# A change to a kernel

A Trainium2 kernel in Tile for eight cores. Each change is traced through the code before it is run; then its result is given, and at the end why.

## The inputs

From the reference program:

~~~python
D_MODEL = 2048
BATCH = 1
SEQ = 256
DEPTH = 1
GLA_HEADS = 4
GLA_DK = D_MODEL // 16
GLA_DV = D_MODEL // 8
GLA_GATE_RANK = 16
GLA_GATE_TAU = 16.0
GLA_CHUNK = 64
CONV_WIDTH = 4
NSA_HEADS = 8
NSA_KV_HEADS = 2
NSA_GROUP = NSA_HEADS // NSA_KV_HEADS
NSA_HEAD_DIM = 128
CMP_BLOCK = 32
CMP_STRIDE = 16
CMP_HIDDEN = 128
SEL_BLOCK = 64
SEL_TOPK = 16
WINDOW = 512
Q_BLOCK = 128
D_FF = -(-8 * D_MODEL // (3 * 256)) * 256
EPS = 1e-6
NEG = -1e30
GLA_QK = GLA_HEADS * GLA_DK
GLA_VW = GLA_HEADS * GLA_DV
GLA_QKV = 2 * GLA_QK + GLA_VW
NSA_QW = NSA_HEADS * NSA_HEAD_DIM
NSA_KVW = NSA_KV_HEADS * NSA_HEAD_DIM
MIX_WIDTH = GLA_VW + NSA_QW
PROJ_SIZES = (GLA_QKV, GLA_GATE_RANK, GLA_VW, NSA_QW, NSA_KVW, NSA_KVW, NSA_KVW, NSA_KVW, NSA_KVW, NSA_KVW, 3 * NSA_HEADS)
PROJ_WIDTH = sum(PROJ_SIZES)
kernel_name = 'hybrid_gla_nsa_block'
_drawn_inputs = setup_float32
def setup_float32(seed: int = 0) -> dict:
    key = jax.random.key(0)
    ks = jax.random.split(key, 22)
    def dense(k, shape, fan_in):
        return jax.random.normal(k, shape, jnp.float32) * fan_in ** -0.5
    def gain(k, d):
        return 1.0 + 0.02 * jax.random.normal(k, (DEPTH, d), jnp.float32)
    dh = NSA_HEAD_DIM
    return {
        'x': jax.random.normal(ks[0], (BATCH, SEQ, D_MODEL), jnp.float32),
        'attn_norm_g': gain(ks[1], D_MODEL),
        'w_in': dense(ks[2], (DEPTH, D_MODEL, PROJ_WIDTH), D_MODEL),
        'gla_conv_w': dense(ks[3], (DEPTH, CONV_WIDTH, GLA_QKV), CONV_WIDTH),
        'gla_gate_w2': dense(ks[4], (DEPTH, GLA_GATE_RANK, GLA_QK), GLA_GATE_RANK),
        'gla_gate_b': 0.02 * jax.random.normal(ks[5], (DEPTH, GLA_QK), jnp.float32),
        'gla_norm_g': gain(ks[6], GLA_DV),
        'nsa_q_norm_g': gain(ks[7], dh),
        'nsa_kc_norm_g': gain(ks[8], dh),
        'nsa_ks_norm_g': gain(ks[9], dh),
        'nsa_kw_norm_g': gain(ks[10], dh),
        'cmp_k_pos': 0.1 * jax.random.normal(ks[11], (DEPTH, CMP_BLOCK, dh), jnp.float32),
        'cmp_k_w1': dense(ks[12], (DEPTH, CMP_BLOCK * dh, CMP_HIDDEN), CMP_BLOCK * dh),
        'cmp_k_w2': dense(ks[13], (DEPTH, CMP_HIDDEN, dh), CMP_HIDDEN),
        'cmp_v_pos': 0.1 * jax.random.normal(ks[14], (DEPTH, CMP_BLOCK, dh), jnp.float32),
        'cmp_v_w1': dense(ks[15], (DEPTH, CMP_BLOCK * dh, CMP_HIDDEN), CMP_BLOCK * dh),
        'cmp_v_w2': dense(ks[16], (DEPTH, CMP_HIDDEN, dh), CMP_HIDDEN),
        'w_out': dense(ks[17], (DEPTH, MIX_WIDTH, D_MODEL), MIX_WIDTH),
        'ffn_norm_g': gain(ks[18], D_MODEL),
        'w_gate': dense(ks[19], (DEPTH, D_MODEL, D_FF), D_MODEL),
        'w_up': dense(ks[20], (DEPTH, D_MODEL, D_FF), D_MODEL),
        'w_down': dense(ks[21], (DEPTH, D_FF, D_MODEL), D_FF),
    }
def setup_float32(seed=0):
    import zlib
    import numpy as np
    out = dict(_drawn_inputs(seed))
    spreads = {}
    factors = {'attn_norm_g': 4.508,
     'gla_gate_w2': 4.034,
     'gla_gate_b': 187.674,
     'gla_norm_g': 6.426,
     'nsa_q_norm_g': 8.0,
     'nsa_kc_norm_g': 200.0,
     'nsa_ks_norm_g': 8.0,
     'nsa_kw_norm_g': 8.0,
     'cmp_k_pos': 8.0,
     'ffn_norm_g': 13.061,
     'cmp_v_pos': 8.0}
    for name, (base, spread) in spreads.items():
        noise = np.random.default_rng([zlib.crc32(name.encode()), seed]).standard_normal(out[name].shape)
        drawn = base * np.exp(spread * noise) if base else spread * noise
        out[name] = __import__('jax').numpy.asarray(drawn.astype(out[name].dtype))
    for name, factor in factors.items():
        out[name] = (out[name] * factor).astype(out[name].dtype)
    return out
def setup_inputs():
    return {k: jnp.asarray(v).astype(jnp.bfloat16) for k, v in setup_float32(0).items()}
~~~

## The kernel

This version passes the check below. Parts that the changes do not touch are left out, as marked.

~~~python
from contextlib import ExitStack
import concourse.bass as bass
from concourse import mybir
from concourse.masks import make_identity
F32 = mybir.dt.float32
F16 = mybir.dt.float16
BF = mybir.dt.bfloat16
A = mybir.ActivationFunctionType
OP = mybir.AluOpType
AX = mybir.AxisListType
ALL8 = ("core_a", "core_b", "hbm")
GROUPS = [list(range(8))]
EPS = 1e-6
NEG = -1e30
FF = 704
CHUNKS = ((0, 384), (384, 320))
def input_shard_spec():
    return {
        "w_out": (None, None, ALL8),
        "w_gate": (None, None, ALL8),
        "w_up": (None, None, ALL8),
# ... lines 22 to 24 left out
def kernel(tc, ins, outs):
    nc = tc.nc
    out = outs[0]
    x = ins["x"][0]
    w_in = ins["w_in"][0]
    pid = nc.partition_id()
    with (
        tc.tile_pool(name="sb", bufs=1) as sb,
        ExitStack() as early,
        tc.manual_schedule(engines={mybir.EngineType.SP, mybir.EngineType.PE}),
        tc.tile_pool(name="ps", bufs=8, space=bass.MemoryType.PSUM) as pp,
    ):
        def bank(shape, dtype=F32, name="bk"):
# ... lines 38 to 45 stand in the diff
        recv_m = [sb.tile([128, 8, 256], BF, name=f"recv_m{i}") for i in range(2)]
        send_g = [sb.tile([128, 129], F32, name=f"send_g{i}") for i in range(2)]
        recv_g = [sb.tile([128, 8, 129], F32, name=f"recv_g{i}") for i in range(2)]
        recvs = [recv_kv, recv_h, *recv_d, *recv_m, *recv_g]
        h32 = [sb.tile([128, 256], F32, name=f"h32{i}") for i in range(2)]
        rf = [sb.tile([128, 1], F32, name=f"rf{i}") for i in range(2)]
        rowT = sb.tile([128, 18], F32, name="rowT")
        wo = sb.tile([128, 16, 256], BF, name="wo")
        xm = sb.tile([128, 2, 256], BF, name="xm")
        wg = sb.tile([128, 16, FF], BF, name="wg")
        wu = sb.tile([128, 16, FF], BF, name="wu")
        id_bf = sb.tile([128, 128], BF, name="id_bf")
        id_f = sb.tile([128, 128], F32, name="id_f")
        ones_bf = sb.tile([128, 1], BF, name="ones_bf")
        hTs = [sb.tile([128, 2, 128], F32, name=f"hT{i}") for i in range(2)]
        sqhs = [sb.tile([128, 2, 128], BF, name=f"sqh{i}") for i in range(2)]
        mhalf = sb.tile([128, 4], F32, name="mhalf")
        ea = early.enter_context(tc.tile_pool(name="ea", bufs=1))
        wk = early.enter_context(tc.tile_pool(name="wk", bufs=2))
        xt = ea.tile([128, 2, 2048], BF, name="xt")
        for i in range(2):
            nc.sync.dma_start(out=xt[:, i, :], in_=x[i * 128:(i + 1) * 128, :])
        rows = ea.tile([18, 128], BF, name="rows")
        nc.scalar.dma_start(out=rows[0:16, :], in_=ins["attn_norm_g"][0].rearrange("(k p) -> k p", p=128))
        nc.scalar.dma_start(out=rows[16:18, :], in_=ins["ffn_norm_g"][0].rearrange("(k p) -> k p", p=128))
        make_identity(nc, id_bf[:])
        id_h = ea.tile([128, 128], F16, name="id_h")
# ... lines 73 to 91 stand in the diff
                in_=w_in[:, src0].rearrange("(k p) n -> p k n", p=128),
            )
        def rsqrt_mean(dst, src, n):
# ... lines 95 to 100 stand in the diff
        for i in range(2):
# ... lines 102 to 122 stand in the diff
                    )
                else:
                    for a in range(4):
                        k = 4 * kk + a
                        nc.scalar.activation(nT[:, k, i * 128:(i + 1) * 128], pb[:, a, :], A.Copy, scale=rowT[:, k:k + 1])
        def proj_T(dst, c0, m):
            for k in range(16):
                nc.tensor.matmul(dst, w[:, k, c0:c0 + m], nT[:, k, :], start=k == 0, stop=k == 15)
        def proj(dst, i, c0, n):
            for k in range(16):
                nc.tensor.matmul(dst, nT[:, k, i * 128:(i + 1) * 128], w[:, k, c0:c0 + n], start=k == 0, stop=k == 15)
        with tc.collective(replica_groups=GROUPS, shared_outs=[r[:] for r in recvs], sems=6) as cc:
            s_kv, s_h, s_m0, s_m1, s_g0, s_g1 = cc.sems
            s_m, s_g = (s_m0, s_m1), (s_g0, s_g1)
            def gather(s, dst, src):
                n = cc.remote_dma_broadcast_einops(dst[:], src[:], remote_sem=s, repeat="R p f -> S p R f")
                cc.wait_inc(s, n, acquire=[dst[:]])
            def scatter(s, dst, src):
                n = cc.remote_dma_broadcast_einops(dst[:], src[:], remote_sem=s, rearrange="R P S F -> S P R F")
                cc.wait_inc(s, n, acquire=[dst[:]])
            with tc.If(pid < 4) as arm:
                h = nc.s_assert_within(pid, 0, 3, skip_runtime_bounds_check_because="this arm runs on cores 0 to 3 only")
                gather(s_kv, recv_d[0], send_d)
                gather(s_h, recv_d[1], send_d)
                load_cols(0, 256, bass.ds(h * 256 + 2064, 256))
                load_cols(256, 16, slice(2048, 2064))
                load_cols(272, 128, bass.ds(h * 128 + 512, 128))
                gw2 = ea.tile([16, 128], BF, name="gw2")
                nc.sync.dma_start(out=gw2[:], in_=ins["gla_gate_w2"][0][:, bass.ds(h * 128, 128)])
                rows2 = ea.tile([17, 128], BF, name="rows2")
                cw = ins["gla_conv_w"][0]
                for c, c0 in enumerate((h * 128, h * 128 + 512, h * 256 + 1024, h * 256 + 1152)):
                    nc.sync.dma_start(out=rows2[4 * c:4 * c + 4, :], in_=cw[:, bass.ds(c0, 128)])
                nc.sync.dma_start(out=rows2[16:17, :], in_=ins["gla_gate_b"][0:1, bass.ds(h * 128, 128)])
                load_cols(400, 128, bass.ds(h * 128, 128))
# ... lines 158 to 163 stand in the diff
                    out=tri[:], in_=tri[:], pattern=[[1, 128]], compare_op=OP.is_ge, fill=0.0, base=0, channel_multiplier=-1
                )
                st = ea.tile([128, 384], BF, name="st")
                nc.gpsimd.memset(st[:], 0.0)
                ke = ea.tile([128, 8, 256], BF, name="ke")
                nc.gpsimd.memset(ke[:], 0.0)
                kx = ea.tile([128, 8, 256], BF, name="kx")
                row2T = ea.tile([128, 17], F32, name="row2T")
                lrT = ea.tile([16, 256], F16, name="lrT")
                lr = ea.tile([128, 2, 16], F16, name="lr")
                uq = [ea.tile([128, 256], F16, name=f"uq{c}") for c in range(4)]
                diag = ea.tile([128, 16, 128], F16, name="diag")
# ... lines 176 to 179 left out
                pog = [bank([128, 272]) for _ in range(2)]
# ... lines 181 to 183 left out
                p2 = bank([128, 17], BF)
                nc.tensor.transpose(p2[:], rows2[:], id_bf[0:17, 0:17])
                nc.vector.tensor_copy(row2T[:], p2[:])
                def project(c, c0):
                    pq = bank([128, 256])
                    proj_T(pq[:], c0, 128)
                    nc.vector.tensor_copy(uq[c][:], pq[:])
                def conv_silu(c):
                    for t in range(4):
                        jj = 4 * c + t
                        nc.gpsimd.tensor_scalar(diag[:, jj, :], id_h[:], row2T[:, jj:jj + 1], None, OP.mult)
                    pv = bank([128, 256])
# ... lines 196 to 198 left out
                    th = wk.tile([128, 256], F32, name="th")
                    nc.scalar.activation(th[:], pv[:], A.Tanh, scale=0.5)
                    nc.vector.scalar_tensor_tensor(qk[:, c, :], th[:], 1.0, pv[:], OP.add, OP.mult)
                plr = bank([16, 256], F16)
                for i in range(2):
                    nc.tensor.transpose(plr[:, i * 128:(i + 1) * 128], lr[:, i, :], id_h[:])
                nc.vector.tensor_copy(lrT[:], plr[:])
                project(1, 272)
                pz = bank([128, 256])
                nc.tensor.matmul(pz[:], gw2[:], lrT[:], start=True, stop=True)
                za = wk.tile([128, 256], F32, name="za")
                zm = wk.tile([128, 256], F32, name="zm")
                nc.scalar.activation(za[:], pz[:], A.Abs, bias=row2T[:, 16:17])
                nc.vector.tensor_scalar(zm[:], pz[:], row2T[:, 16:17], 0.0, OP.add, OP.min)
                nc.scalar.activation(za[:], za[:], A.Exp, scale=-1.0)
                nc.scalar.activation(za[:], za[:], A.Ln, bias=1.0)
                nc.vector.tensor_tensor_scan(Bc[:], zm[:], za[:], 0.0, OP.add, OP.subtract)
                refs = wk.tile([128, 8], F32, name="refs")
                nc.vector.tensor_scalar(refs[:], Bc[:, 15::32], 1.0 / 16, None, OP.mult)
                qx = wk.tile([128, 256], F32, name="qx")
                bq = wk.tile([128, 256], F32, name="bq")
# ... lines 220 to 225 left out
                for r in range(8):
                    n = 32 * (r + 1)
                    nc.scalar.activation(kx[:, r, 0:n], Bc[:, 0:n], A.Exp, scale=-1.0 / 16, bias=refs[:, r:r + 1])
                nc.scalar.activation(qx[:], bq[:], A.Exp, scale=1.0 / 16)
                nc.vector.tensor_scalar(qx[:], qx[:], 1e30, 128 ** -0.5 / 8, OP.min, OP.mult)
                project(0, 400)
                conv_silu(1)
                for r in range(8):
                    n = 32 * (r + 1)
                    nc.vector.scalar_tensor_tensor(
                        ke[:, r, 0:n], kx[:, r, 0:n], 1e30, qk[:, 1, 0:n], OP.min, OP.mult
# ... lines 237 to 239 left out
                nc.vector.tensor_tensor(qt[:], qx[:], qk[:, 0, :], OP.mult)
                project(3, 656)
                conv_silu(2)
                pst = bank([128, 384])
# ... lines 244 to 250 left out
                nc.scalar.copy(st[:, 128:256], pst[:, 128:256])
                nc.vector.copy_predicated(st[:, 256:384], tri[:].bitcast(mybir.dt.uint32), pst[:, 256:384])
                sgs = []
                for i in range(2):
                    sg = wk.tile([128, 256], F32, name="sg")
                    nc.scalar.activation(sg[:], pog[i][:, 0:256], A.Tanh, scale=0.5)
                    nc.vector.scalar_tensor_tensor(sg[:], sg[:], 1.0, pog[i][:, 0:256], OP.add, OP.mult)
                    nc.vector.scalar_tensor_tensor(sg[:], sg[:], 0.5, gnb[:], OP.mult, OP.mult)
                    sgs.append(sg)
                conv_silu(3)
                pvs = [bank([128, 256], BF) for _ in range(2)]
                for c in range(2):
                    for i in range(2):
                        nc.tensor.transpose(pvs[i][:, c * 128:(c + 1) * 128], qk[:, 2 + c, i * 128:(i + 1) * 128], id_bf[:])
# ... lines 265 to 267 left out
                for i in range(2):
                    po = bank([128, 256])
# ... lines 270 to 274 left out
                    jk = wk.tile([128, 256], F32, name="jk")
                    rs = wk.tile([128, 1], F32, name="rs")
                    nc.scalar.activation(jk[:], po[:], A.Square, scale=1.0 / 16, accum_out=rs[:])
                    rsqrt_mean(rs[:], rs[:], 1)
                    mx = wk.tile([128, 256], BF, name="mx")
                    nc.vector.scalar_tensor_tensor(mx[:], po[:], rs[:], sgs[i][:], OP.mult, OP.mult)
                    mxs.append(mx)
                for i in range(2):
                    pm = bank([128, 256], BF)
                    for c in range(2):
                        nc.tensor.transpose(pm[:, c * 128:(c + 1) * 128], mxs[i][:, c * 128:(c + 1) * 128], id_bf[:])
# ... lines 286 to 320 stand in the diff
                    out=mcaus[:], in_=mcaus[:], pattern=[[-1, 128]], compare_op=OP.is_ge, fill=NEG, base=0, channel_multiplier=1
                )
                mcmp = ea.tile([128, 2, 2, 15], BF, name="mcmp")
                nc.gpsimd.memset(mcmp[:], 0.0)
                nc.gpsimd.affine_select(
                    out=mcmp[:], in_=mcmp[:], pattern=[[128, 2], [0, 2], [-16, 15]], compare_op=OP.is_ge, fill=NEG, base=-31,
                    channel_multiplier=1,
                )
                valid = ea.tile([128, 2], F32, name="valid")
                nc.gpsimd.memset(valid[:], 1.0)
# ... lines 331 to 414 stand in the diff
                    S = 128 * (i + 1)
                    ps_ = bank([128, 2, S])
                    for a in range(2):
                        nc.tensor.matmul(ps_[:, a, :], qT[:, i, hh, :], kT[:, a, 0:S], start=True, stop=False)
# ... lines 419 to 453 stand in the diff
                    ppt = bank([128, 2, S], BF)
                    for a in range(2):
                        for s in range(i + 1):
                            nc.tensor.transpose(
                                ppt[:, a, s * 128:(s + 1) * 128], prs[i, hh][:, a, s * 128:(s + 1) * 128], id_bf[:]
                            )
                    prT = ea.tile([128, 2, S], BF, name=f"prT{i}{hh}")
                    if n % 2:
                        nc.scalar.copy(prT[:], ppt[:])
# ... lines 463 to 473 stand in the diff
                sc = wk.tile([128, 2, 2, 15], F32, name="sc")
                mx4 = wk.tile([128, 4], F32, name="mx4")
# ... lines 476 to 482 stand in the diff
                nc.vector.tensor_reduce(sm4[:], sc4, AX.X, OP.add)
                nc.vector.reciprocal(sm4[:], sm4[:])
                nc.vector.tensor_tensor(
                    sm4[:].rearrange("p (i h) -> p i h", h=2), sm4[:].rearrange("p (i h) -> p i h", h=2), gate3[:, :, 0::3], OP.mult
                )
                nc.vector.tensor_tensor(pcb[:], sc4, sm4[:].unsqueeze(2).to_broadcast([128, 4, 15]), OP.mult)
                poms = {}
                for i, hh in units:
                    po = poms[i, hh] = bank([128, 128])
                    for a in range(2):
                        for s in range(i + 1):
                            nc.tensor.matmul(
                                po[:], kvs[:, 2 * a + 1, s, :], prTs[i, hh][:, a, s * 128:(s + 1) * 128],
                                start=a == 0 and s == 0, stop=False,
                            )
                for i in range(2):
                    ppc = bank([15, 2, 128], BF)
                    for hh in range(2):
                        nc.tensor.transpose(ppc[:, hh, :], pcb[:, 2 * i + hh, :], id_bf[:])
                    pcT = wk.tile([15, 2, 128], BF, name="pcT")
                    nc.vector.tensor_copy(pcT[:], ppc[:])
                    for hh in range(2):
                        nc.tensor.matmul(poms[i, hh][:], vc[:], pcT[:, hh, :], start=False, stop=True)
# ... lines 506 to 542 stand in the diff
            send_o = [la.tile([128, 256], BF, name=f"send_o{i}") for i in range(2)]
            recv_o = [la.tile([128, 8, 256], BF, name=f"recv_o{i}") for i in range(2)]
            for i in range(2):
                nc.vector.memset(send_f[i][1][64:128, 256:384], 0.0)
            wd = la.tile([128, 8, 6, 256], BF, name="wd")
            wdn = ins["w_down"][0].rearrange("(r f) n -> f r n", r=8)
            for m in range(5):
                track(nc.sync.dma_start(out=wd[:, :, m, :], in_=wdn[m * 128:m * 128 + 128]))
            track(nc.sync.dma_start(out=wd[0:64, :, 5, :], in_=wdn[640:704]))
            recvs = [*recv_f[0], *recv_f[1], *recv_o]
            with tc.collective(replica_groups=GROUPS, shared_outs=[r[:] for r in recvs], sems=len(recvs)) as cc:
                sems = list(cc.sems)
                def exchange(dst, src):
                    s = sems.pop(0)
                    n = cc.remote_dma_broadcast_einops(dst[:], src[:], remote_sem=s, repeat="R p f -> S p R f")
                    cc.wait_inc(s, n, acquire=[dst[:]])
                for i in range(2):
                    nc.vector.tensor_reduce(
                        rf[i][:], recv_g[i][:, :, 128:129].rearrange("p r o -> p o r"), AX.X, OP.add
                    )
                    rsqrt_mean(rf[i][:], rf[i][:], 1)
                def finish(i, c, hd):
                    n = CHUNKS[c][1]
                    phd = bank([128, 3, 128], BF)
                    for m in range(3):
                        mw = min(128, n - 128 * m)
                        nc.tensor.transpose(phd[0:mw, m, :], hd[:, m * 128:m * 128 + mw], id_bf[:])
# ... lines 570 to 575 left out
                    exchange(recv_f[i][c], send_f[i][c])
                def h_rows(i):
                    pht = bank([128, 256])
                    for c in range(2):
                        nc.tensor.transpose(pht[:, c * 128:(c + 1) * 128], hTs[i][:, c, :], id_f[:])
                    nc.scalar.copy(h32[i][:], pht[:])
                pds = [None, None]
                def down(i, ks):
                    if pds[i] is None:
                        pds[i] = bank([128, 256], name=f"pd{i}")
                    for n in ks:
                        c, r, m = n // 24, n // 3 % 8, n % 3
                        mm = 3 * c + m
                        kw = 64 if mm == 5 else 128
                        nc.tensor.matmul(
                            pds[i][:], recv_f[i][c][0:kw, r, m * 128:m * 128 + 128], wd[0:kw, r, mm, :],
# ... lines 592 to 594 left out
                for i in range(2):
                    for c, (c0, n) in enumerate(CHUNKS):
                        pg = bank([128, n])
                        pu = bank([128, n])
# ... lines 599 to 623 left out
~~~

## The check

Each version is built for the chip and then run in the instruction-level simulator with its race detector on. The run must end, and the outputs must be finite and agree with the reference within bounds. A version can fail by a data race, a semaphore race, a deadlock, NaN or inf, wrong values, a read of memory that it has not written, or a refusal by the build. The simulator fills memory that was never written with NaN and refuses most reads of bytes that still belong to an earlier tile. Tile gives a tile its slot at its first write; tiles of one tag take their slots in the order in which the code first writes them, while other ready work may be reordered; a deadlock over slots is found when the kernel is built.

## Change 1, to the kernel above

~~~diff
--- before.py
+++ after.py
@@ -38,8 +38,8 @@
             return pp.tile(shape, dtype, name=name, tag="bk")
         send_kv = sb.tile([128, 8, 256], F16, name="send_kv")
         recv_kv = sb.tile([128, 8, 256], F16, name="recv_kv")
-        send_h = sb.tile([128, 8, 15], F32, name="send_h")
-        recv_h = sb.tile([128, 8, 15], F32, name="recv_h")
+        send_h = sb.tile([128, 30], F16, name="send_h")
+        recv_h = sb.tile([128, 8, 30], F16, name="recv_h")
         send_d = sb.tile([128, 4], F32, name="send_d")
         recv_d = [sb.tile([128, 8, 4], F32, name=f"recv_d{i}") for i in range(2)]
         send_m = [sb.tile([128, 256], BF, name=f"send_m{i}") for i in range(2)]
@@ -73,19 +73,33 @@
         nc.vector.memset(mhalf[:], -0.5)
         warm = ea.tile([128, 4], F32, name="warm")
         nc.scalar.activation(warm[:], mhalf[:], A.Exp)
-        nc.vector.tensor_copy(id_h[:], id_bf[:])
+        nc.gpsimd.tensor_copy(id_h[:], id_bf[:])
         nc.vector.tensor_copy(id_f[:], id_bf[:])
         nc.vector.memset(ones_bf[:], 1.0)
         nc.vector.memset(send_d[:], 0.0)
         w = ea.tile([128, 16, 792], BF, name="w")
+        SYNC = mybir.DependencyInfo(mybir.DependencyClass.Sync, mybir.DependencyReason.DATA)
         chain = []
-        def track(d):
+        def track(d, *after):
+            if len(chain) > 2:
+                tc.add_manual_dep(d.ins, chain[-3].ins.name, SYNC, reason="bounded prefetch depth")
+            for one in after:
+                tc.add_manual_dep(d.ins, one.ins.name, SYNC, reason="the exchange goes first")
             chain.append(d)
-            if len(chain) > 3:
-                tc.add_manual_dep(
-                    d.ins, chain[-4].ins.name, mybir.DependencyInfo(mybir.DependencyClass.Sync, mybir.DependencyReason.DATA),
-                    reason="bounded prefetch depth",
-                )
+        def load_ffn(c, qr, *after):
+            c0, n = CHUNKS[c]
+            for dst, nm in ((wg, "w_gate"), (wu, "w_up")):
+                track(nc.sync.dma_start(
+                    out=dst[:, qr * 4:qr * 4 + 4, c0:c0 + n],
+                    in_=ins[nm][0][qr * 512:qr * 512 + 512, c0:c0 + n].rearrange("(k p) n -> p k n", p=128),
+                ), *after)
+        def load_out():
+            track(nc.sync.dma_start(out=wo[:], in_=ins["w_out"][0].rearrange("(k p) n -> p k n", p=128)))
+            track(nc.sync.dma_start(out=xm[:], in_=x[:, bass.ds(pid * 256, 256)].rearrange("(i p) n -> p i n", p=128)))
+        def keep_warm(n):
+            pw = bank([128, 128])
+            for _ in range(n):
+                nc.tensor.matmul(pw[:], id_bf[:], id_bf[:], start=True, stop=True)
         def load_cols(dst0, n, src0):
             nc.sync.dma_start(
                 out=w[:, :, dst0:dst0 + n],
@@ -95,6 +109,7 @@
             nc.vector.tensor_scalar(dst, src, 1.0 / n, EPS, OP.mult, OP.add)
             nc.gpsimd.tensor_tensor(dst, dst, mhalf[0:dst.shape[0], 0:dst.shape[1]], OP.pow)
         nT = ea.tile([128, 16, 256], F16, name="nT")
+        keep_warm(24)
         pt = bank([128, 18], BF)
         nc.tensor.transpose(pt[:], rows[:], id_bf[0:18, 0:18])
         nc.vector.tensor_copy(rowT[:], pt[:])
@@ -102,21 +117,27 @@
             ssq = ea.tile([128, 2], F32, name=f"ssq{i}")
             jka = ea.tile([128, 1024], BF, name=f"jka{i}")
             jkb = ea.tile([128, 1024], BF, name=f"jkb{i}")
-            nc.scalar.activation(jka[:], xt[:, i, 0:1024], A.Square, scale=2048 ** -0.5, accum_out=ssq[:, 0:1])
-            nc.vector.scalar_tensor_tensor(
-                jkb[:], xt[:, i, 1024:2048], 1.0 / 2048, xt[:, i, 1024:2048], OP.mult, OP.mult, accum_out=ssq[:, 1:2]
-            )
+            if i == 0:
+                nc.scalar.activation(jka[:], xt[:, i, 0:1024], A.Square, scale=2048 ** -0.5, accum_out=ssq[:, 0:1])
+                nc.vector.scalar_tensor_tensor(
+                    jkb[:], xt[:, i, 1024:2048], 1.0 / 2048, xt[:, i, 1024:2048], OP.mult, OP.mult, accum_out=ssq[:, 1:2]
+                )
+            else:
+                nc.vector.scalar_tensor_tensor(
+                    jkb[:], xt[:, i, 1024:2048], 1.0 / 2048, xt[:, i, 1024:2048], OP.mult, OP.mult, accum_out=ssq[:, 1:2]
+                )
+                nc.scalar.activation(jka[:], xt[:, i, 0:1024], A.Square, scale=2048 ** -0.5, accum_out=ssq[:, 0:1])
             rstd = ea.tile([128, 1], F32, name=f"rstd{i}")
             nc.vector.scalar_tensor_tensor(rstd[:], ssq[:, 0:1], EPS, ssq[:, 1:2], OP.add, OP.add)
             nc.gpsimd.tensor_tensor(rstd[:], rstd[:], mhalf[:, 0:1], OP.pow)
             dg = ea.tile([128, 128], F16, name=f"dg{i}")
-            nc.vector.tensor_scalar(dg[:], id_h[:], rstd[:], None, OP.mult)
+            nc.gpsimd.tensor_scalar(dg[:], id_h[:], rstd[:], None, OP.mult)
             for kk in range(4):
                 pb = bank([128, 4, 128])
                 for a in range(4):
                     k = 4 * kk + a
                     nc.tensor.matmul(pb[:, a, :], xt[:, i, k * 128:(k + 1) * 128], dg[:], start=True, stop=True)
-                if kk % 2 == 0:
+                if kk % 2 == 0 or (i == 1 and kk == 3):
                     nc.vector.tensor_tensor(
                         nT[:, 4 * kk:4 * kk + 4, i * 128:(i + 1) * 128], pb[:],
                         rowT[:, 4 * kk:4 * kk + 4].unsqueeze(2).to_broadcast([128, 4, 128]), OP.mult,
@@ -158,6 +179,9 @@
                 load_cols(528, 256, bass.ds(h * 256 + 1024, 256))
                 gnb = ea.tile([128, 256], BF, name="gnb")
                 nc.sync.dma_start(out=gnb[:], in_=ins["gla_norm_g"][0:1, :].to_broadcast([128, 256]))
+                load_out()
+                for qr in range(4):
+                    load_ffn(0, qr)
                 tri = ea.tile([128, 128], F32, name="tri")
                 nc.gpsimd.memset(tri[:], 1.0)
                 nc.gpsimd.affine_select(
@@ -286,35 +310,44 @@
                     nc.scalar.copy(send_m[i][:], pm[:])
                     gather(s_m[i], recv_m[i], send_m[i])
             with arm.Else():
+                chain.clear()
                 j = nc.s_assert_within(pid, 4, 7, skip_runtime_bounds_check_because="this arm runs on cores 4 to 7 only") - 4
                 kv = j // 2
-                par = j % 2
-                w1 = ea.tile([128, 16, 128], BF, name="w1")
-                w2 = ea.tile([128, 2, 128], BF, name="w2")
-                rows3 = ea.tile([20, 128], BF, name="rows3")
-                row3T = ea.tile([128, 20], F32, name="row3T")
+                w1 = ea.tile([128, 16, 256], BF, name="w1")
+                w2 = ea.tile([128, 128], BF, name="w2")
+                rows3 = ea.tile([4, 128], BF, name="rows3")
+                rowsp = ea.tile([16, 256], BF, name="rowsp")
+                row3T = ea.tile([128, 4], F32, name="row3T")
+                posT = ea.tile([128, 2, 16], F16, name="posT")
                 qa = ea.tile([128, 2, 262], F32, name="qa")
-                qa_n = ea.tile([128, 2, 2, 128], F16, name="qa_n")
+                qh = ea.tile([128, 2, 256], F16, name="qh")
                 gate3 = ea.tile([128, 2, 6], F32, name="gate3")
+                for n, nm in enumerate(("nsa_q_norm_g", "nsa_kc_norm_g", "nsa_ks_norm_g", "nsa_kw_norm_g")):
+                    nc.gpsimd.dma_start(out=rows3[n:n + 1, :], in_=ins[nm][0:1, :])
                 load_cols(0, 256, bass.ds(j * 256 + 4624, 256))
                 load_cols(256, 256, bass.ds(j * 256 + 3088, 256))
                 load_cols(512, 6, bass.ds(j * 6 + 5648, 6))
-                load_cols(520, 256, bass.ds(kv * 256 + 4112, 256))
-                for n, (nm, isk) in enumerate((("k", pid < 6), ("v", pid >= 6))):
+                load_cols(520, 128, bass.ds(j * 128 + 4112, 128))
+                for nm, mine in (("k", pid < 6), ("v", pid >= 6)):
                     nc.sync.dma_start(
-                        out=w1[:],
-                        in_=ins[f"cmp_{nm}_w1"][0][bass.ds(par * 2048, 2048), :].rearrange("(p d) n -> d p n", d=128),
-                        cond=isk,
-                    )
+                        out=w1[:], in_=ins[f"cmp_{nm}_w1"][0].rearrange("(g p e) n -> p g (e n)", p=128, e=2), cond=mine
+                    )
+                for nm, mine in (("k", pid < 6), ("v", pid >= 6)):
                     nc.sync.dma_start(
-                        out=rows3[0:16, :], in_=ins[f"cmp_{nm}_pos"][0][bass.ds(par * 16, 16), :], cond=isk
-                    )
-                for n, nm in enumerate(("nsa_q_norm_g", "nsa_kc_norm_g", "nsa_ks_norm_g", "nsa_kw_norm_g")):
-                    nc.sync.dma_start(out=rows3[16 + n:17 + n, :], in_=ins[nm][0:1, :])
-                for n, nm in enumerate(("k", "v")):
-                    nc.sync.dma_start(out=w2[:, n, :], in_=ins[f"cmp_{nm}_w2"][0])
+                        out=rowsp[:], in_=ins[f"cmp_{nm}_pos"][0].rearrange("(g u) d -> g (u d)", u=2), cond=mine
+                    )
+                    nc.sync.dma_start(out=w2[:], in_=ins[f"cmp_{nm}_w2"][0], cond=mine)
+                load_out()
+                load_ffn(0, 0)
+                pw4 = ea.tile([128, 4, 4], F32, name="pw4")
+                nc.vector.memset(pw4[:], 0.0)
+                nc.vector.memset(pw4[:, 0::2, :], -0.5)
+                perm = ea.tile([128, 2, 2, 128], F16, name="perm")
+                nc.vector.memset(perm[:], 0.0)
+                for e in range(2):
+                    for u in range(2):
+                        nc.vector.tensor_copy(perm[:, e, u, u * 64:u * 64 + 64], id_h[:, e::2])
                 nc.gpsimd.memset(send_kv[:, 0:4, :], 0.0)
-                nc.gpsimd.memset(send_h[:, 0:4, :], 0.0)
                 mcaus = ea.tile([128, 128], BF, name="mcaus")
                 nc.gpsimd.memset(mcaus[:], 0.0)
                 nc.gpsimd.affine_select(
@@ -331,84 +364,114 @@
                 nc.gpsimd.affine_select(
                     out=valid[:], in_=valid[:], pattern=[[128, 2]], compare_op=OP.is_ge, fill=0.0, base=-31, channel_multiplier=1
                 )
+                rk = wk.tile([128, 2, 2], F32, name="rk")
+                pks = []
                 for i in range(2):
                     pk = bank([128, 256])
                     proj(pk[:], i, 0, 256)
+                    kj = wk.tile([128, 128], F32, name="kj")
                     for v in range(2):
-                        nc.vector.tensor_copy(
+                        nc.scalar.activation(
+                            kj[:], pk[:, v * 128:(v + 1) * 128], A.Square, scale=128 ** -0.5, accum_out=rk[:, i, v:v + 1]
+                        )
+                    pks.append(pk)
+                rk4 = rk[:].rearrange("p i v -> p (i v)")
+                nc.vector.tensor_scalar(rk4, rk4, EPS, None, OP.add)
+                nc.gpsimd.tensor_tensor(rk4, rk4, pw4[:, bass.ds(j, 1), :].rearrange("p a b -> p (a b)"), OP.pow)
+                for i in range(2):
+                    for v in range(2):
+                        nc.vector.tensor_scalar(
                             send_kv[:, 4 + 2 * v:6 + 2 * v, i * 128:(i + 1) * 128],
-                            pk[:, v * 128:(v + 1) * 128].unsqueeze(1).to_broadcast([128, 2, 128]),
+                            pks[i][:, v * 128:(v + 1) * 128].unsqueeze(1).to_broadcast([128, 2, 128]),
+                            rk[:, i, v:v + 1], None, OP.mult,
                         )
                 scatter(s_kv, recv_kv, send_kv)
                 for i in range(2):
                     pq = bank([128, 262])
                     proj(pq[:], i, 256, 262)
                     nc.scalar.copy(qa[:, i, :], pq[:])
+                    nc.vector.tensor_copy(qh[:, i, :], pq[:, 0:256])
                 sq = wk.tile([128, 2, 256], F32, name="sq")
                 nc.scalar.activation(sq[:], qa[:, :, 0:256], A.Square, scale=128 ** -0.5)
-                rq = wk.tile([128, 4], F32, name="rq")
+                rq = ea.tile([128, 4], F32, name="rq")
                 nc.vector.tensor_reduce(rq[:], sq[:].rearrange("p i (h d) -> p (i h) d", d=128), AX.X, OP.add)
                 rsqrt_mean(rq[:], rq[:], 1)
-                nc.vector.tensor_tensor(
-                    qa_n[:],
-                    qa[:, :, 0:256].rearrange("p i (h d) -> p i h d", d=128),
-                    rq[:].rearrange("p (i h) -> p i h", h=2).unsqueeze(3).to_broadcast([128, 2, 2, 128]),
-                    OP.mult,
-                )
-                p3 = bank([128, 20], BF)
-                nc.tensor.transpose(p3[:], rows3[:], id_bf[0:20, 0:20])
+                cT = ea.tile([128, 256], F16, name="cT")
+                pc = bank([128, 256])
+                proj_T(pc[:], 520, 128)
+                nc.scalar.copy(cT[:], pc[:])
+                p3 = bank([128, 4], BF)
+                nc.tensor.transpose(p3[:], rows3[:], id_bf[0:4, 0:4])
                 nc.vector.tensor_copy(row3T[:], p3[:])
                 gs = wk.tile([128, 3], F32, name="gs")
-                nc.vector.tensor_scalar(gs[:], row3T[:, 17:20], row3T[:, 16:17], 128 ** -0.5, OP.mult, OP.mult)
-                ca = ea.tile([128, 2, 15, 16], F16, name="ca")
-                cT = ea.tile([128, 2, 256], F32, name="cT")
-                for v in range(2):
-                    pc = bank([128, 256])
-                    proj_T(pc[:], 520 + 128 * v, 128)
-                    nc.scalar.copy(cT[:, v, :], pc[:])
-                    nc.vector.tensor_tensor(
-                        ca[:, v, :, :],
-                        cT[:, v, bass.ds(par * 16, 240)].rearrange("p (b o) -> p b o", o=16),
-                        row3T[:, 0:16].unsqueeze(1).to_broadcast([128, 15, 16]),
-                        OP.add,
-                    )
-                ph = bank([128, 2, 15])
-                for p in range(16):
-                    nc.tensor.matmul(ph[:], w1[:, p, :], ca[:, :, :, p], start=p == 0, stop=p == 15)
-                for v in range(2):
-                    nc.vector.tensor_copy(
-                        send_h[:, 4 + 2 * v:6 + 2 * v, :], ph[:, v, :].unsqueeze(1).to_broadcast([128, 2, 15])
-                    )
-                scatter(s_h, recv_h, send_h)
+                nc.vector.tensor_scalar(gs[:], row3T[:, 1:4], row3T[:, 0:1], 128 ** -0.5, OP.mult, OP.mult)
                 qT = ea.tile([128, 2, 2, 128], F16, name="qT")
                 pq = bank([128, 2, 2, 128], F16)
                 for i in range(2):
                     for hh in range(2):
-                        nc.tensor.transpose(pq[:, i, hh, :], qa_n[:, i, hh, :], id_h[:])
+                        nc.tensor.transpose(pq[:, i, hh, :], qh[:, i, hh * 128:(hh + 1) * 128], id_h[:])
                 nc.vector.tensor_copy(qT[:], pq[:])
+                ca = ea.tile([128, 2, 128], F16, name="ca")
+                pca = bank([128, 2, 256])
+                for e in range(2):
+                    for u in range(2):
+                        nc.tensor.matmul(pca[:, e, 0:255], perm[:, e, u, :], cT[:, u:u + 255], start=u == 0, stop=u == 1)
+                nc.vector.tensor_copy(ca[:], pca[:, :, 0::2])
+                ppos = bank([128, 2, 16], BF)
+                for e in range(2):
+                    nc.tensor.transpose(ppos[:, e, :], rowsp[:, e::2], id_bf[0:16, 0:16])
+                nc.vector.tensor_copy(posT[:], ppos[:])
+                ph = bank([128, 15])
+                pp_ = bank([128, 1])
+                for g in range(16):
+                    for e in range(2):
+                        nc.tensor.matmul(
+                            pp_[:], w1[:, g, e * 128:(e + 1) * 128], posT[:, e, g:g + 1],
+                            start=g == 0 and e == 0, stop=g == 15 and e == 1,
+                        )
+                for g in range(16):
+                    for e in range(2):
+                        nc.tensor.matmul(
+                            ph[:], w1[:, g, e * 128:(e + 1) * 128], ca[:, e, g:g + 113:8],
+                            start=g == 0 and e == 0, stop=g == 15 and e == 1,
+                        )
+                hk = wk.tile([128, 15], F32, name="hk")
+                ht = wk.tile([128, 15], F32, name="ht")
+                hb = wk.tile([128, 15], F16, name="hb")
+                posb = wk.tile([128, 1], F32, name="posb")
+                nc.vector.tensor_copy(posb[:], pp_[:])
+                nc.vector.tensor_scalar(hk[:], ph[:], posb[:], None, OP.add)
+                nc.scalar.activation(ht[:], hk[:], A.Tanh, scale=0.5)
+                nc.vector.scalar_tensor_tensor(hb[:], ht[:], 1.0, hk[:], OP.add, OP.mult)
+                pz = bank([15, 128])
+                nc.tensor.matmul(pz[:], hb[:], w2[:], start=True, stop=True)
+                zz = wk.tile([15, 2, 128], F16, name="zz")
+                zj = wk.tile([15, 128], F32, name="zj")
+                rc = wk.tile([15, 1], F32, name="rc")
+                nc.scalar.activation(zj[:], pz[:], A.Square, scale=0.5 * 128 ** -0.5, accum_out=rc[:])
+                rsqrt_mean(rc[:], rc[:], 1)
+                nc.vector.tensor_scalar(zz[:, 1, :], pz[:], 0.5, None, OP.mult)
+                nc.vector.tensor_scalar(zz[:, 0, :], pz[:], rc[:], 0.5, OP.mult, OP.mult)
                 gt = wk.tile([128, 2, 6], F32, name="gt")
                 nc.scalar.activation(gt[:], qa[:, :, 256:262], A.Tanh, scale=0.5)
                 nc.vector.tensor_scalar(gate3[:], gt[:], 0.5, 0.5, OP.mult, OP.add)
                 for hh in range(2):
                     nc.vector.tensor_tensor(gate3[:, :, 3 * hh], gate3[:, :, 3 * hh], valid[:], OP.mult)
                 kvs = recv_kv[:, 4:8, :].rearrange("p s (i d) -> p s i d", i=2)
-                kview = kvs.rearrange("p (a b) i d -> p a b i d", b=2)[:, :, 0]
-                kn = wk.tile([128, 2, 2, 128], F32, name="kn")
-                nc.scalar.activation(kn[:], kview, A.Square, scale=128 ** -0.5)
-                rk = wk.tile([128, 4], F32, name="rk")
-                nc.vector.tensor_reduce(rk[:], kn[:].rearrange("p a i d -> p (a i) d"), AX.X, OP.add)
-                rsqrt_mean(rk[:], rk[:], 1)
-                knh = wk.tile([128, 2, 2, 128], F16, name="knh")
-                nc.vector.tensor_tensor(
-                    knh[:], kview, rk[:].rearrange("p (a i) -> p a i", i=2).unsqueeze(3).to_broadcast([128, 2, 2, 128]), OP.mult
-                )
                 kT = ea.tile([128, 2, 256], F16, name="kT")
                 pk = bank([128, 2, 256], F16)
                 for a in range(2):
                     for i in range(2):
-                        nc.tensor.transpose(pk[:, a, i * 128:(i + 1) * 128], knh[:, a, i, :], id_h[:])
-                for a in range(2):
-                    nc.scalar.activation(kT[:, a, :], pk[:, a, :], A.Copy, scale=gs[:, 1 + a:2 + a])
+                        nc.tensor.transpose(pk[:, a, i * 128:(i + 1) * 128], kvs[:, 2 * a, i, :], id_h[:])
+                nc.scalar.activation(kT[:, 0, :], pk[:, 0, :], A.Copy, scale=gs[:, 1:2])
+                nc.vector.tensor_scalar(kT[:, 1, :], pk[:, 1, :], gs[:, 2:3], None, OP.mult)
+                pzt = bank([128, 2, 16], F16)
+                for n in range(2):
+                    nc.tensor.transpose(pzt[:, n, 0:15], zz[:, n, :], id_h[0:15, 0:15])
+                nc.vector.tensor_copy(send_h[:].rearrange("p (n b) -> p n b", n=2), pzt[:, :, 0:15])
+                gather(s_h, recv_h, send_h)
+                for qr in range(1, 4):
+                    load_ffn(0, qr, cc.last_trigger)
                 units = [(i, hh) for i in range(2) for hh in range(2)]
                 psc, nms, sms, prs = {}, {}, {}, {}
                 for i, hh in units:
@@ -419,35 +482,18 @@
                         nc.tensor.matmul(ps_[:, a, S - 128:S], id_bf[:], mcaus[:], start=False, stop=True)
                     nm = ea.tile([128, 2], F32, name=f"nm{i}{hh}")
                     nc.vector.tensor_reduce(nm[:], ps_[:], AX.X, OP.max, negate=True)
+                    rqu = rq[:, 2 * i + hh:2 * i + hh + 1]
+                    nc.vector.tensor_scalar(nm[:], nm[:], rqu, None, OP.mult)
                     pr = ea.tile([128, 2, S], BF, name=f"pr{i}{hh}")
                     sm = ea.tile([128, 2], F32, name=f"sm{i}{hh}")
                     for a in range(2):
-                        nc.scalar.activation(pr[:, a, :], ps_[:, a, :], A.Exp, bias=nm[:, a:a + 1], accum_out=sm[:, a:a + 1])
+                        nc.scalar.activation(pr[:, a, :], ps_[:, a, :], A.Exp, bias=nm[:, a:a + 1], scale=rqu, accum_out=sm[:, a:a + 1])
                     cf = ea.tile([128, 2], F32, name=f"cf{i}{hh}")
                     nc.vector.reciprocal(cf[:], sm[:])
                     nc.vector.tensor_tensor(cf[:], cf[:], gate3[:, i, 3 * hh + 1:3 * hh + 3], OP.mult)
                     for a in range(2):
                         nc.vector.tensor_scalar(pr[:, a, :], pr[:, a, :], cf[:, a:a + 1], None, OP.mult)
                     prs[i, hh] = pr
-                hk = wk.tile([128, 2, 15], F32, name="hk")
-                hv = recv_h[:, 4:8, :].rearrange("p (a b) n -> p a b n", b=2)
-                nc.vector.tensor_tensor(hk[:], hv[:, :, 0], hv[:, :, 1], OP.add)
-                ht = wk.tile([128, 2, 15], F32, name="ht")
-                nc.scalar.activation(ht[:], hk[:], A.Tanh, scale=0.5)
-                nc.vector.tensor_scalar(ht[:], ht[:], 0.5, 0.5, OP.mult, OP.add)
-                hb = wk.tile([128, 2, 15], F16, name="hb")
-                nc.vector.tensor_tensor(hb[:], ht[:], hk[:], OP.mult)
-                pzk = bank([15, 2, 128])
-                for a in range(2):
-                    nc.tensor.matmul(pzk[:, a, :], hb[:, a, :], w2[:, a, :], start=True, stop=True)
-                vc = ea.tile([15, 128], F16, name="vc")
-                zj = wk.tile([15, 128], F32, name="zj")
-                rc = wk.tile([15, 1], F32, name="rc")
-                nc.scalar.activation(zj[:], pzk[:, 0, :], A.Square, scale=128 ** -0.5, accum_out=rc[:])
-                rsqrt_mean(rc[:], rc[:], 1)
-                kcn = wk.tile([15, 128], F16, name="kcn")
-                nc.vector.tensor_scalar(kcn[:], pzk[:, 0, :], rc[:], None, OP.mult)
-                nc.vector.tensor_copy(vc[:], pzk[:, 1, :])
                 prTs = {}
                 for n, (i, hh) in enumerate(units):
                     S = 128 * (i + 1)
@@ -463,11 +509,16 @@
                     else:
                         nc.vector.tensor_copy(prT[:], ppt[:])
                     prTs[i, hh] = prT
-                    if n == 1:
-                        kcT = ea.tile([128, 15], F16, name="kcT")
-                        pkc = bank([128, 16], F16)
-                        nc.tensor.transpose(pkc[:, 0:15], kcn[:], id_h[0:15, 0:15])
-                        nc.vector.tensor_scalar(kcT[:], pkc[:, 0:15], gs[:, 0:1], None, OP.mult)
+                kcT = ea.tile([128, 15], F16, name="kcT")
+                vcT = ea.tile([128, 15], F16, name="vcT")
+                vc = ea.tile([15, 128], F16, name="vc")
+                nc.vector.tensor_scalar(
+                    kcT[:].unsqueeze(1), recv_h[:, bass.ds(kv + 4, 1), 0:15], gs[:, 0:1], None, OP.mult
+                )
+                nc.vector.tensor_copy(vcT[:].unsqueeze(1), recv_h[:, bass.ds(kv + 6, 1), 15:30])
+                pvc = bank([15, 128], F16)
+                nc.tensor.transpose(pvc[:], vcT[:], id_h[:])
+                nc.scalar.copy(vc[:], pvc[:])
                 pcc = bank([128, 2, 2, 15])
                 for i, hh in units:
                     nc.tensor.matmul(pcc[:, i, hh, :], qT[:, i, hh, :], kcT[:], start=True, stop=True)
@@ -476,7 +527,8 @@
                 sm4 = wk.tile([128, 4], F32, name="sm4")
                 pcb = wk.tile([128, 4, 15], BF, name="pcb")
                 sc4 = sc[:].rearrange("p i h n -> p (i h) n")
-                nc.vector.tensor_tensor(sc[:], pcc[:], mcmp[:], OP.add)
+                nc.vector.tensor_tensor(sc[:], pcc[:], rq[:].rearrange("p (i h) -> p i h", h=2).unsqueeze(3).to_broadcast([128, 2, 2, 15]), OP.mult)
+                nc.vector.tensor_tensor(sc[:], sc[:], mcmp[:], OP.add)
                 nc.vector.tensor_reduce(mx4[:], sc4, AX.X, OP.max)
                 nc.vector.tensor_tensor(sc4, sc4, mx4[:].unsqueeze(2).to_broadcast([128, 4, 15]), OP.subtract)
                 nc.scalar.activation(sc[:], sc[:], A.Exp)
@@ -506,37 +558,38 @@
                     nc.scalar.copy(send_m[i][:, 0:128], poms[i, 0][:])
                     nc.vector.tensor_copy(send_m[i][:, 128:256], poms[i, 1][:])
                     gather(s_m[i], recv_m[i], send_m[i])
-            track(nc.sync.dma_start(out=wo[:], in_=ins["w_out"][0].rearrange("(k p) n -> p k n", p=128)))
-            track(nc.sync.dma_start(out=xm[:], in_=x[:, bass.ds(pid * 256, 256)].rearrange("(i p) n -> p i n", p=128)))
-            for c0, n in CHUNKS:
-                for qr in range(4):
-                    for dst, nm in ((wg, "w_gate"), (wu, "w_up")):
-                        track(nc.sync.dma_start(
-                            out=dst[:, qr * 4:qr * 4 + 4, c0:c0 + n],
-                            in_=ins[nm][0][qr * 512:qr * 512 + 512, c0:c0 + n].rearrange("(k p) n -> p k n", p=128),
-                        ))
             early.close()
+            chain.clear()
+            first = None
             for i in range(2):
-                phh = bank([128, 2, 128])
+                sqh = sqhs[i]
+                phs = []
                 for c in range(2):
-                    nc.tensor.matmul(phh[:, c, :], xm[:, i, c * 128:(c + 1) * 128], id_bf[:], start=True, stop=False)
+                    ph = bank([128, 128])
+                    phs.append(ph)
+                    nc.tensor.matmul(ph[:], xm[:, i, c * 128:(c + 1) * 128], id_bf[:], start=True, stop=False)
                     for k in range(16):
-                        nc.tensor.matmul(
-                            phh[:, c, :], wo[:, k, c * 128:(c + 1) * 128],
+                        mm = nc.tensor.matmul(
+                            ph[:], wo[:, k, c * 128:(c + 1) * 128],
                             recv_m[i][:, k // 2, (k % 2) * 128:(k % 2) * 128 + 128], start=False, stop=k == 15,
                         )
-                sqh = sqhs[i]
-                nc.scalar.activation(sqh[:], phh[:], A.Square, scale=2048 ** -0.5)
-                for c in range(2):
+                        first = first or mm
+                    nc.scalar.activation(sqh[:, c, :], ph[:], A.Square, scale=2048 ** -0.5)
                     nc.vector.tensor_scalar(
-                        send_g[i][:, c * 64:(c + 1) * 64].bitcast(BF), phh[:, c, :], rowT[:, 16 + c:17 + c], None, OP.mult
+                        send_g[i][:, c * 64:(c + 1) * 64].bitcast(BF), ph[:], rowT[:, 16 + c:17 + c], None, OP.mult
                     )
                 pss = bank([128, 1])
                 for c in range(2):
                     nc.tensor.matmul(pss[:], sqh[:, c, :], ones_bf[:], start=c == 0, stop=c == 1)
                 nc.vector.tensor_copy(send_g[i][:, 128:129], pss[:])
+                if i == 0:
+                    load_ffn(1, 0, first)
                 gather(s_g[i], recv_g[i], send_g[i])
-                nc.scalar.copy(hTs[i][:], phh[:])
+                for c in range(2):
+                    nc.scalar.copy(hTs[i][:, c, :], phs[c][:])
+            for qr in range(1, 4):
+                load_ffn(1, qr, cc.last_trigger)
+            keep_warm(24)
         with tc.tile_pool(name="la", bufs=1, reuse_waits="tile") as la, tc.tile_pool(name="lw", bufs=2, reuse_waits="tile") as lw:
             send_f = [[la.tile([128, 384], BF, name=f"send_f{i}{c}") for c in range(2)] for i in range(2)]
             recv_f = [[la.tile([128, 8, 384], BF, name=f"recv_f{i}{c}") for c in range(2)] for i in range(2)]
~~~

### Trace

**Step 1. The hunks.**
- `send_h` becomes [128, 30] F16 and `recv_h` [128, 8, 30] F16.
- `id_h` moves to GpSimd. `track` takes extra dependencies, and `load_ffn`, `load_out`, `keep_warm` are new.
- One warm bank is added. For i = 1 the square order swaps, `dg` moves to GpSimd, and kk = 3 goes to VectorE.
- The first arm loads `wo`, `xm` and chunk 0 of `wg`/`wu`.
- The Else arm gets one compression per core, new layouts for `w1`, `rowsp`, `perm`, raw `qh`, and sender-side key norms.
- `s_h` becomes a gather. `rq` is applied inside Exp and to the compressed scores.
- The tail has separate banks per c, one `hTs` copy per c, and chunk 1 loads with dependencies.

**Step 2. Prologue.** `dg` is `id_h` times a [128, 1] fp32 scalar, all SBUF, so GpSimd may run it. The Trainium skill warns that Pool instructions are no barrier between Q7 cores. Here producer and consumer use the same partitions, and Tile orders tracked tiles besides. `keep_warm(24)` writes a [128, 128] fp32 bank that nobody reads; its source `id_bf` is written by `make_identity`. The slot frees after the last matmul. The kk = 3, i = 1 branch computes the same product with `rowT` broadcast.

**Step 3. `track`.** Before: append, then depend on `chain[-4]` if more than 3. Now: depend on `chain[-3]` before the append if more than 2. These name the same DMA. Can a dependency cross arms? Else begins with `chain.clear()`, and the tail clears after `early.close()`. None crosses.

**Step 4. Are all weights loaded once per core?** First arm: `load_out()` and qr 0..3 of chunk 0. Else: `load_out()`, qr 0, then `range(1, 4)`. Tail: chunk 1 qr 0 at i == 0, then 1..3. Rows qr·512 to qr·512+511 map to k = 4qr..4qr+3. Columns are 0:384 and 384:704. Complete.

**Step 5. Columns.** The offsets are 2048, 2064, 3088, 4112 (kc), 4368 (vc), 4624 (ks), 4880 (vs), 5136 (kw), 5392 (vw), 5648. `j * 128 + 4112` gives j = 0, 1 the kc heads 0, 1 and j = 2, 3 the vc heads 0, 1. `pid < 6` selects the k weights for j = 0, 1, which agrees. 520 + 128 = 648 lies within 792.

**Step 6. Sender-side norm.** j = 0 and 2 send keys, 1 and 3 values. `pw4[:, 0::2, :]` is -0.5, the rest 0, so values are multiplied by x^0 = 1. `rk` is filled by four `accum_out` columns before `rk4` is used, and shapes are [128, 4] on both sides. `tensor_scalar` writes slots 4+2v and 5+2v with head v, and cores 4, 5 have kv = 0. The receiver's slots 4..7 hold ks, vs, kw, vw, and `kvs[:, 2 * a, i, :]` is the key. Slots 0..3 are still zeroed by the memset. The removed receiver norm leaves no reader of `knh`.

**Step 7. Compression indices.** `"(g p e) n"` with row = g·256 + 2p + e, and row = o·128 + d, gives o = 2g+u, p = 64u + d//2, e = d%2. `perm[:, e, u, 64u + k] = id_h[:, 2k + e]` selects d = 2k+e into row 64u+k. `cT[:, u:u + 255]` for u = 1 is tokens 1..255, inside 256. `pca[:, :, 0::2]` reads columns 0..254 only, and 0:255 were written. `ca[:, e, m]` holds tokens 2m, 2m+1.
For g = 0, `0:113:8` gives m = 0..112, 15 values; for g = 7, 7..119; for g = 15, 15..127. Block b at 16b+2g+u gives m = 8b+g. Correct.
Does e = 1's start clear e = 0's sum in the shared bank? The Trainium skill's PSUM page says bits are cleared, not data, and e = 0 has already finished with u = 1. Harmless.

**Step 8. Positions.** `rowsp[:, e::2]` at column 2p+e is (u, d) under the same map, so `posT[:, e, g]` pairs with `w1[:, g, e]`. Transposed rows hold 16 elements, an even count. `pp_` and `ph` occupy different banks, so their starts do not meet.

**Step 9. MLP scale.** `hb = (tanh(h/2) + 1)·h` is twice silu. `pz` is doubled; the Square scale 0.5·128^-0.5 undoes it, and `zz` carries 0.5 in both slots. `pzt` transposes have 15 two-byte columns: the page says an odd count zeroes the next half-word. That is index 15, unread by `pzt[:, :, 0:15]`; n = 1 starts at 32 bytes, aligned.

**Step 10. Exchange over `s_h`.** Cores 4..7 write `recv_h` slots 4..7 on all cores; cores 0..3 write `recv_d[1]`. Readers take `kv + 4` (4 or 5) columns 0:15 and `kv + 6` (6 or 7) columns 15:30. Slots 0..3 stay unwritten and unread. `send_h` gets all 30 columns from one copy, so dropping the memset is safe. Both arms now call the same broadcast, with n computed from different sizes (16 and 60 bytes a row). Whether n depends on size is not printed; the old version already mixed a gather and a scatter on this semaphore, and `s_kv` still does.

**Step 11. Query norm inside softmax.** `qT` is raw; `rq` column 2i+hh scales scores per query row. `nm` is the negated max times positive `rqu`, and Exp computes rqu·s - rqu·max. The mask -1e30 scaled by `rq` remains hugely negative and finite. Compressed scores are multiplied by `rq`, then the mask is added. `rq` is now in `ea`, and no other tile shares its tag, so it survives. `gs` columns are kc, ks, kw: `gs[:, 0:1]` on `kcT`, 1 and 2 on `kT`. Each operand keeps at most one PSUM tensor. The fp16 roundings are about as many as before: `cT` replaces the rounded sum, and `qh` replaces the normalised q.

**Step 12. Banks and same-bank reads.** `pk` is read by ScalarE for a = 0 and VectorE for a = 1; tail `ph` is read by both as well. Tile serialises same-bank accesses of two engines. Live banks: `pks` 2, then `pq`; the tail holds 2 + `pss`, plus 2 of the previous i. Below 8, and each waiter's reader depends on nothing later.

**Step 13. Waits on SP.** `load_ffn(1, 0, first)` waits for the first `wo` matmul. That needs `wo`, issued earlier on SP, and `recv_m[0]`, sent by arms that precede it. `cc.last_trigger` is taken after the gather it names. No cycle. Its definition is not printed; use needs `.ins`, as `track` reads.

**Step 14. Space.** `w1` grows by 4096 bytes and `rowsp`, `perm`, `posT`, `pw4` add about 1.6 KiB. `cT` and `ca` shrink by about 2 KiB, and doubled `kn`, `knh` free 6 KiB against about 2 KiB for `kj` and `zz`. The balance falls.

**Step 15. Weighing.** No fault was followed to its end. The riskiest new access is the dynamic read of `recv_h`; `gather(s_h, recv_h, send_h)` with acquire closes it. Remaining doubt lies in `cc.last_trigger`, writes to shared tiles in both arms, and fp16 accuracy. The forecast is a pass.

Verdict before the run: it passes the check (chance of passing: 80 in 100).

### Result

The version passed the check.

## Why change 1 passed

A near version deadlocked:

~~~text
concourse.bass_interp.DeadlockException: Deadlock detected!
Core 0, ins I-275, BassTileConditionalBlock from kernel.py::164 deadlocked waiting for instruction I-303, InstDMACopy from kernel.py::92 to complete in instruction I-275
Core 0, ins I-275, BassTileConditionalBlock from kernel.py::164 deadlocked waiting for instruction I-304, InstDMACopy from kernel.py::92 to complete in instruction I-275
Core 0, ins I-1034, BassTilePoolBoundary (release boundary of pool wk) from kernel.py::560 deadlocked waiting for instruction I-532, InstTensorScalarPtr from kernel.py::282 to complete in instruction I-1034
[cut]
~~~

From that version to this one:

~~~diff
--- before.py
+++ after.py
@@ -311,4 +311,5 @@
                     gather(s_m[i], recv_m[i], send_m[i])
             with arm.Else():
+                chain.clear()
                 j = nc.s_assert_within(pid, 4, 7, skip_runtime_bounds_check_because="this arm runs on cores 4 to 7 only") - 4
                 kv = j // 2
@@ -559,4 +560,5 @@
                     gather(s_m[i], recv_m[i], send_m[i])
             early.close()
+            chain.clear()
             first = None
             for i in range(2):
~~~

The place most easily broken is the list `chain`, which both arms and the tail share. By `chain[-3]` each tracked DMA gets a Sync dependency on the DMA three back. In the first arm `load_out()` and four `load_ffn(0, qr)` leave 2 + 8 = 10 entries. Without the clear at the top of Else, that arm's first three tracked DMAs would name the last three of them, all from `load_ffn`. Those lie in the other arm of the same If.

The near version shows the result. The conditional block I-275 waits for I-303 and I-304, DMA copies issued in `load_ffn`: by the code above, the block waits for its own contents. The rule comes from the message and from Tile's scheduling of an If as one unit. I-303 and I-304 are likely first-arm DMAs; three such edges are expected, two are printed. The stuck `wk` release, I-1034, likely follows, since I-532 appears to sit in that block.

Here `chain.clear()` opens Else, so no edge joins the arms. The second clear, after `early.close()`, keeps the tail from naming Else DMAs, which cores 0 to 3 do not execute. A version with only one of the clears was not run.

On a chip. No chip run of this version is shown, and a pass in the simulator leaves that open.

The trace in hindsight. Step 3 decided it: it asked "Can a dependency cross arms?" and closed it with both clears, though it did not say that a crossing would make the If wait for itself. Step 15 then ranked the `recv_h` read as riskiest instead.

Step 1 is wrong that one warm bank is added: `keep_warm(24)` is called in the prologue and again at the end of the tail, so there are two, and step 12's count of tail banks leaves the second out. Its bound of 8 still holds.

Step 10 left open whether n depends on size. It does not: each sender's push adds 2, 16 in all, and arms may announce separately. Steps 10 and 13 rested on unprinted definitions; the pass settles that `cc.last_trigger` is usable there, and step 15's doubts on both-arm writes and fp16 accuracy, for this check in the simulator.

To carry over. When a helper keeps a Python list of earlier instructions and adds manual dependencies from it, check that the list is emptied at the Else of a Tile If whose arms both call the helper, and after the join if the tail calls it too.
